# A change to a kernel

A Trainium2 kernel in raw Bass. Each change is traced through the code before it is run; then its result is given, and at the end why.

## The inputs

From the reference program:

~~~python
D_MODEL = 1024
BATCH = 1
SEQ = 512
DEPTH = 1
HEAD_DIM = 64
N_BRANCHES = 4
BRANCH_WIDTH = D_MODEL // 4
A_HEADS = BRANCH_WIDTH // HEAD_DIM
A_PATTERNS = ((128, 1), (512, 4), (2048, 16))
A_BLOCK = 128
B_HEADS = BRANCH_WIDTH // HEAD_DIM
B_LATENT = D_MODEL // 16
IDX_HEADS = 8
IDX_DIM = 32
TOPK_MAX = 256
TOPK_DIV = 4
Q_BLOCK = 128
C_HEADS = 4
C_KEY_DIM = 32
C_VAL_DIM = BRANCH_WIDTH // C_HEADS
C_GATE_RANK = 16
C_GATE_TAU = 16.0
C_CHUNK = 64
D_HEADS = 4
D_HEAD_SIZE = BRANCH_WIDTH // D_HEADS
D_DECAY_RANK = 16
D_ICLR_RANK = 16
D_GATE_RANK = 32
D_GN_EPS = 64e-5
D_IN_WIDTH = 3 * BRANCH_WIDTH + D_DECAY_RANK + D_ICLR_RANK + D_GATE_RANK
RPB_BUCKETS = 32
RPB_MAX_DIST = 2048
RPB_HEADS = A_HEADS + B_HEADS
MOE_GROUPS = 4
MOE_PER_GROUP = 8
MOE_EXPERTS = MOE_GROUPS * MOE_PER_GROUP
MOE_TOPK = 2
MOE_HIDDEN = 256
DN_ALPHA = (2 * DEPTH) ** 0.25
DN_BETA = (8 * DEPTH) ** -0.25
LN_EPS = 1e-5
IN_WIDTH = sum(w for _, w in IN_SPLITS)
DEPTH_2 = 2
GRID_W = 64
def setup_inputs(seed=0):
    out = dict(first_inputs(seed))
    for name, value in second_inputs(seed + 1).items():
        if name != "x":
            out[name + "_2"] = value
    return out
def setup_inputs(seed=0):
    import zlib
    import numpy as np
    out = dict(_drawn_inputs(seed))
    spreads = {}
    factors = {'b_kv_gain': 3.473,
     'c_norm_gain': 3.212,
     'd_w2': 3.517,
     'd_a0': 3.596,
     'd_k_k': 8.0,
     'd_k_a': 3.297,
     'd_gn_w': 4.162,
     'd_gn_b': 8.0,
     'router_g_bias': 6.278,
     'router_e_bias': 6.493,
     'norm_mem_g_2': 8.0,
     'ret_norm_g_2': 6.73,
     'pool_scale_2': 4.256,
     'na_q_norm_g_2': 8.0,
     'na_k_norm_g_2': 8.0,
     'na_rpb_2': 56.615,
     'mem_q_norm_g_2': 8.0,
     'mem_k_norm_g_2': 8.0,
     'norm_ffn_g_2': 2.965}
    for name, (base, spread) in spreads.items():
        noise = np.random.default_rng([zlib.crc32(name.encode()), seed]).standard_normal(out[name].shape)
        drawn = base * np.exp(spread * noise) if base else spread * noise
        out[name] = __import__('jax').numpy.asarray(drawn.astype(out[name].dtype))
    for name, factor in factors.items():
        out[name] = (out[name] * factor).astype(out[name].dtype)
    return out
~~~

## The kernel

This version passes the check below. Parts that the changes do not touch are left out, as marked.

~~~python
import math
from contextlib import ExitStack, contextmanager
import numpy as np
import concourse.bass as bass
from concourse import mybir
F32 = mybir.dt.float32
F32R = mybir.dt.float32r
ALU = mybir.AluOpType
ACT = mybir.ActivationFunctionType
AX = mybir.AxisListType
SEQ, D, FF, LAYERS, EXPERTS = 512, 1024, 2816, 2, 32
KT = D // 128
CHUNK = 2048
SLOTS = 2
# ... lines 15 to 21 left out
FIRST_CHUNKS = 37
MOE_CHUNKS = 3
LAYER_CHUNKS = 68
CHUNKS = FIRST_CHUNKS + EXPERTS * MOE_CHUNKS + LAYERS * LAYER_CHUNKS
ROWS = 64
OVERFLOW = 2 * (-(-(2 * SEQ // (ROWS + 1)) // 2))
BASE_PASSES, OVER_PASSES = EXPERTS // 2, OVERFLOW // 2
PASSES = BASE_PASSES + OVER_PASSES
PASS_ORDER = [("over", n // 3) if n % 3 == 2 else ("base", 2 * (n // 3) + n % 3) for n in range(PASSES)]
PLACE = {p: n for n, p in enumerate(PASS_ORDER)}
PASS_CHUNKS = 6
# ... lines 33 to 54 left out
class Kernel:
    def __init__(self, nc, dram):
        self.nc, self.dram, self.tensors = nc, dram, 0
class Order:
    def __init__(self, engine, sem):
        self.engine, self.sem, self.n = engine, sem, 0
    def __call__(self, instruction):
        instruction.then_inc(self.sem, 1)
        self.n += 1
        self.engine.wait_ge(self.sem, self.n)
class Stream:
    def __init__(self, nc, ctx, dram):
        self.dram = dram
        self.raw = ctx.enter_context(nc.sbuf_tensor("w_raw", [128, SLOTS, CHUNK], F32))
# ... lines 69 to 72 left out
        self.split = ctx.enter_context(nc.semaphore("w_split"))
# ... lines 74 to 88 left out
    def load(self, sp, upto=None):
        for c in range(self.n_loaded, self.to_load if upto is None else upto):
            if c >= SLOTS:
                sp.wait_ge(self.split, self.turn + (c - SLOTS + 1))
            sp.dma_start(self.raw[:, c % SLOTS, :], self.dram[self.turn + (self.skipped + c), :, :]).then_inc(
                self.loaded[c % SLOTS], 16)
        self.n_loaded = max(self.n_loaded, self.to_load)
    def divide(self, pool, upto=None):
        upto = self.to_split if upto is None else upto
        for c in range(self.n_split, upto):
# ... lines 99 to 102 left out
            pool.tensor_tensor(self.hi[:, s, :], self.raw[:, s, :], self.zero[:, 0:1].to_broadcast([128, CHUNK]),
                               ALU.add).then_inc(self.rounded, 1)
            pool.wait_ge(self.rounded, self.turn + (c + 1))
            pool.tensor_tensor(self.lo[:, s, :], self.raw[:, s, :], self.hi[:, s, :].bitcast(F32),
                               ALU.subtract).then_inc(self.split, 1)
        self.n_split = upto
    def round(self, act, c):
# ... lines 110 to 113 left out
        act.activation(self.hi[:, s, :], self.raw[:, s, :], ACT.Copy).then_inc(self.rounded, 1)
    def subtract(self, engine, upto=None):
        upto = self.to_split if upto is None else upto
        for c in range(self.n_split, upto):
            s = c % SLOTS
            engine.wait_ge(self.rounded, self.turn + (c + 1))
            engine.tensor_tensor(self.lo[:, s, :], self.raw[:, s, :], self.hi[:, s, :].bitcast(F32),
# ... lines 121 to 155 left out
class EarlyGates:
# ... lines 157 to 164 left out
    def load(self, sp, chunk):
        sp.dma_start(self.k.ws.raw[:, chunk % 2, :], self.k.ws.dram[self.first + chunk, :, :]).then_inc(
            self.loaded[chunk % 2], 16)
    def begin(self, sp):
        sp.dma_start(self.x[:, :, :], self.k.dram["xT"]).then_inc(self.x_in, 16)
        for chunk in range(2):
            self.load(sp, chunk)
    def fill(self, pe, n):
        if self.blocks == 0:
            pe.wait_ge(self.x_in, 16)
        for b in range(self.blocks, self.blocks + n):
# ... lines 176 to 182 left out
            mm = pe.matmul(self.k.bank[self.banks[j]][:, :], self.k.ws.raw[:, c % 2, 128 * (b % 16):128 * (b % 16) + 128],
# ... lines 184 to 214 left out
        engines = (nc.sync, nc.scalar, nc.vector, nc.tensor, nc.gpsimd)
# ... lines 216 to 233 left out
def split_start(k):
    names = ("zeroed", "consts_in", "x_in", "rounded_x", "split_x")
    def scalar(act, zeroed, consts_in, x_in, rounded_x, split_x):
        act.dma_start(k.res[:, :, :], k.dram["xT"]).then_inc(x_in, 16)
# ... lines 238 to 241 left out
        act.dma_start(k.consts[:, :], k.dram["consts"][:, 0:KEPT]).then_inc(consts_in, 16)
        act.dma_start(k.first_consts[:, :], k.dram["consts"][:, KEPT:CONSTS]).then_inc(consts_in, 16)
        act.dma_start(k.par1[:, :], k.dram["params1"]).then_inc(consts_in, 16)
        act.dma_start(k.mats1[:, :], k.dram["mats1"]).then_inc(consts_in, 16)
# ... lines 246 to 267 left out
def project(k, tiles, out, token_major, moving=None, n_moving=SEQ, first=None, aside=None):
    ws = k.ws
# ... lines 270 to 274 left out
    with stage(k, "product_ready", "product_copied", "rows_ready", "rows_copied", *first_names, *aside_names) as (
# ... lines 276 to 278 left out
        def _(sp):
            if "sync" in first_run:
                first_run["sync"](sp, *first_sems)
            if "loads" in aside_run:
                aside_run["loads"](sp, *aside_sems)
# ... lines 284 to 339 left out
def norm_programs(k, src, gain, bias, eps, mean, buffers, hi=None, lo=None, out=None, n=SEQ, loads=()):
# ... lines 341 to 345 left out
    def sync(sp, summed, mean_ready, centred, squared, square_used, log_ready, rstd_ready, scaled,
             rounded, tile_done, order, loads_in):
        for dst, from_dram in loads:
# ... lines 349 to 362 left out
    def scalar(act, summed, mean_ready, centred, squared, square_used, log_ready, rstd_ready, scaled,
# ... lines 364 to 374 left out
        if hi is not None:
            if loads:
                act.wait_ge(loads_in, 16 * len(loads))
# ... lines 378 to 381 left out
    def vector(dve, summed, mean_ready, centred, squared, square_used, log_ready, rstd_ready, scaled,
# ... lines 383 to 390 left out
        if loads:
            dve.wait_ge(loads_in, 16 * len(loads))
# ... lines 393 to 434 left out
    ws = k.ws
# ... lines 436 to 585 left out
    ws = k.ws
# ... lines 587 to 780 left out
def distance_bias(k, bias_dram, rows, tab, out):
    names = ("rows_in", "bias_ready", "bias_copied", "bias_stored")
    def loads(sp, rows_in, *_):
        sp.dma_start(rows[0:34, :], k.dram["dist_rows"]).then_inc(rows_in, 16)
        sp.dma_start(tab[0:34, :], k.dram["rpb"]).then_inc(rows_in, 16)
# ... lines 786 to 803 left out
    return names, dict(loads=loads, scalar=scalar, tensor=tensor, vector=vector)
# ... lines 805 to 927 left out
def mixers_ab(k, pj, av, bias_dram):
# ... lines 929 to 932 left out
    with memory(k, low_t=(4, 128), kv_t=(4, 128), strips=(4, STRIP)) as (lowt, kvt, strips):
# ... lines 934 to 938 left out
        units, loads = [], []
        for head in range(8):
            loads.append((strips[:, head % 4, :],
# ... lines 942 to 957 left out
        attention(k, units, [yb[:, p, :] for p in range(4)], yb[:, 4:8, :], strip_loads=loads, gates=k.gates)
# ... lines 959 to 1094 left out
def mixer_d(k, pj, av, cv):
# ... lines 1096 to 1110 left out
    with memory(k, tl=(SEQ,), zs=(2, 4)) as (tl, zs):
# ... lines 1112 to 1252 left out
        pairs = lambda rows: [rows[:, t:t + 2, :].rearrange("p a n -> p (a n)") for t in (0, 2)]
        free = cg + [wk[8], wk[9], rs[0], rs[1], low, pj[:, V, :], pj[:, V + 1, :]] + pairs(av) + pairs(cv)
# ... lines 1255 to 1271 left out
    before = lambda c, n: SETS * (c // 2) + n
# ... lines 1273 to 1438 left out
                    last = dve.tensor_tensor(ln["pq"][:, :, 0:128], ln["ed"][:, :, :], wide("ident", 4), ALU.add)
                elif n == 1:
                    for p in range(2):
                        m = bank[2 + p][:, :].rearrange("p (h g t) -> p h g t", h=2, g=2)
                        hs = slice(p, 4, 2)
                        step(dve.tensor_tensor(ln["nt"][:, hs, :], m[:, :, 0, :], wide("up", 2), ALU.mult))
                        last = dve.tensor_tensor(ln["ki"][:, hs, :], m[:, :, 1, :], wide("up_diag", 2), ALU.mult)
                        if p == 0:
                            step(last)
                elif n == 2:
                    last = dve.tensor_tensor(ln["pq"][:, :, 128:256], ln["el"][:, :, :], four(bank[0][:, :]), ALU.add)
                elif n == 3:
                    last = grow(ln["pq2"], ln["pq"], bank[2:4])
                elif n == 4:
                    last = grow(ln["pq"], ln["pq2"], bank[2:4])
                elif n == 5:
                    last = grow(ln["pq2"], ln["pq"], bank[2:4])
                elif n == 6:
                    for p in range(2):
                        last = dve.tensor_tensor(ln["bi"][:, p:4:2, :],
                                                 bank[2 + p][:, 0:256].rearrange("p (h t) -> p h t", h=2),
                                                 wide("up_diag", 2), ALU.mult)
                        if p == 0:
                            step(last)
                elif n == 7:
                    last = dve.tensor_copy(ln["s2"][:, :, :], four(bank[2][:, :]))
                elif n <= 11:
                    last = dve.tensor_tensor(ln["x"], ln["x"], four(bank[0][:, :]), ALU.add)
                elif n == 12:
                    last = dve.tensor_copy(ln["rr"].rearrange("p (h v) -> p h v", h=4)[:, 0:4:2, :],
                                           bank[1][:, 0:128].rearrange("p (h v) -> p h v", h=2))
                elif n == 13:
                    last = dve.tensor_copy(ln["uu"], bank[3][:, 0:256])
                else:
                    b = bank[2][:, 0:128].rearrange("p (a t) -> p a t", a=2)
                    if c:
                        step(dve.tensor_tensor(z[:, :, :], z[:, :, :], b, ALU.add))
                    else:
                        step(dve.tensor_copy(z[:, :, :], b))
                    step(dve.tensor_scalar(z[:, 0, :], z[:, 0, :], zs[:, 0, c:c + 1], None, ALU.mult))
                    last = dve.tensor_scalar(z[:, 1, :], z[:, 1, :], zs[:, 1, c:c + 1], None, ALU.mult)
                last.then_inc(taken[c % 2], 1)
def moe(k, gain1, bias1, gain2, bias2):
    ws = k.ws
    c0 = FIRST_CHUNKS - EARLY_CHUNKS
    expert0 = FIRST_CHUNKS
    assert ws.n_loaded == c0 and ws.n_split == c0 and ws.blocks == 16 * c0
    ws.skipped, ws.limit = EARLY_CHUNKS + EXPERTS * MOE_CHUNKS, None
    ws.plan(0)
    ws.to_load = c0 + SLOTS
    ident, ones, up, numbers = const(k, "ident"), const(k, "ones"), const(k, "up"), const(k, "count")
    route_bias = k.mats1[:, 512:548]
    four = lambda name: const(k, name).rearrange("p (q e) -> p q e", q=4)
    norm_names = norm_programs(k, k.res, gain1, bias1, k.eps[:, 0:1], True, (None,) * 5, out=k.res)[0]
    with memory(k, ring=(8, CHUNK), work=(13 * SEQ,), xt=(3, KT * 128), xtm=(4, D),
                router=(KT, 36), lg=(4, 36), pick=(4, 4), m=(4, 8), le=(4, 32), wide=(4, 32), hot=(2, 4, 32),
                gates=(2, 4), mask=(4, 32), rank=(4, 32), per=(4, 32), cmp=(OVERFLOW, 32), at=(8, 8),
                slot=(2, PASSES), weight_row=(MOE_CHUNKS, OVERFLOW), stats=(4, 12), moments=(4, 4), ids=("i", 2, PASSES),
                weight_ids=("i", MOE_CHUNKS, OVERFLOW)) as (
            ring, work, xt, xtm, router, lg, pick, m, le, wide, hot, gates, mask, rank, per, cmp, at, slot,
            weight_row, stats, moments, ids, weight_ids), \
            stage(k, "router_in", "logits_ready", "exp_ready", "best_ready", "rows_turned", "rows_out", "rows_stored",
                  "mask_ready", "ranks_ready", "places_ready", "slots_ready", "weights_placed", "ids_ready", "vector_order",
                  *(f"chunk_in{n}" for n in range(2 * PASS_CHUNKS)), "g_used", "x_cleared",
                  "x_turned", "x_low", "x_high", "silu_ready", "mixed", "turned",
                  "turned_copied", "y_ready", "y_low", "y_high", "picked_in0", "picked_in1", "picked_in2", "picked_in3", "summed_y",
                  "rstd_done", "normed", "back_turned", "res_ready", "res_ready2", "tail_square_used", "tail_log_ready", "squared_rows", "params_in", *norm_names, drained=True) as (
                block, router_in, logits_ready, exp_ready, best_ready, rows_turned, rows_out, rows_stored,
                mask_ready, ranks_ready, places_ready, slots_ready, weights_placed, ids_ready, order,
                chunk_in0, chunk_in1, chunk_in2, chunk_in3, chunk_in4, chunk_in5, chunk_in6, chunk_in7, chunk_in8,
                chunk_in9, chunk_in10, chunk_in11, g_used, x_cleared,
                x_turned, x_low, x_high, silu_ready, mixed, turned,
                turned_copied, y_ready, y_low, y_high, picked_in0, picked_in1, picked_in2, picked_in3, summed_y,
                rstd_done, normed, back_turned, res_ready, res_ready2, square_used, log_ready, squared_rows, params_in, *norm_sems):
        nrm = work[:, :].rearrange("p (a n) -> p a n", n=SEQ)
        norm = norm_programs(k, k.res, gain1, bias1, k.eps[:, 0:1], True,
                             (nrm[:, 0:2, :], nrm[:, 0:3, :], nrm[:, 3, :], nrm[:, 4, :], nrm[:, 5:13, :]),
                             out=k.res)[1]
        half_of_res = lambda a: k.res[:, 4 * a:4 * a + 4, :].rearrange("p a n -> p (a n)")
        slots = [ws.raw[:, 0, :], ws.raw[:, 1, :], *(ring[:, n, :] for n in range(8)), half_of_res(0), half_of_res(1)]
# ... lines 1519 to 1525 stand in the diff
        y_rows = [work[:, D * s:D * s + D] for s in (3, 4)]
        small = [work[:, 5 * D + 256 * s:5 * D + 256 * s + 256] for s in range(6)]
        silu, mid, hid = small[0:2], small[2:4], small[4:6]
        first_y = [ring[:, 2, 0:D], ring[:, 2, D:2 * D], x_rows[0], x_rows[1]]
        second_y = [ring[:, 0, 0:D], ring[:, 0, D:2 * D], ring[:, 1, 0:D], ring[:, 1, D:2 * D]]
        row_hot = [work[:, 3 * D + 128 * n:3 * D + 128 * n + 128] for n in range(8)]
        block_hot = [work[:, 4 * D + PASSES * n:4 * D + PASSES * n + PASSES] for n in range(8)]
        squares = [work[:, D * n:D * n + D].rearrange("p (t n) -> p t n", n=128) for n in (2, 3)]
        halves = [slice(0, SEQ), slice(SEQ, 2 * SEQ)]
        tile = lambda t: slice(128 * t, 128 * t + 128)
        side_rows = [slice(ROWS * s, ROWS * s + ROWS) for s in range(2)]
        columns_of = lambda t, side: slice(128 * t + ROWS * side, 128 * t + ROWS * side + ROWS)
        column = [n if kind == "base" else BASE_PASSES + n for kind, n in PASS_ORDER]
        last_even = PASSES - 2
        assert PASSES % 2 == 0
        def wait_chunk(engine, b, part, side):
            kind, n = PASS_ORDER[b]
            if kind == "over":
# ... lines 1544 to 1550 stand in the diff
            elif b >= 2:
                engine.wait_ge(y_ready, 2 * (b - 2) + 2)
        @block.sync
        def _(sp):
# ... lines 1555 to 1566 stand in the diff
                sp.dma_start(k.rows_dram[128 * q:128 * q + 128, :], xtm[:, q, :]).then_inc(rows_stored, 16)
            sp.wait_ge(rows_turned, 8)
# ... lines 1569 to 1575 stand in the diff
            for s in range(2):
                sp.wait_ge(scattered[s], 16 * ((PASSES + 1 - s) // 2))
            for q in range(4):
                for p, y in ((0, first_y), (1, second_y)):
                    r = SEQ * p + 128 * q
                    sp.dma_start(y[q], k.picked_dram[r:r + 128, :]).then_inc(picked_in[q], 16)
            ws.to_load = c0 + SLOTS + 1
            ws.load(sp)
            sp.dma_start(k.par2[:, :], k.dram["params2"][0, :, :]).then_inc(params_in, 16)
            sp.wait_ge(params_in, 16)
        @block.gpsimd
        def _(pool):
            weight_rows = ws.dram.rearrange("c p n -> (c p) n")
            def gather(b):
                if b < 3:
                    if b == 0:
                        pool.wait_ge(x_cleared, 1)
                        pool.wait_ge(ids_ready, 1)
                        pool.wait_ge(rows_stored, 64)
                else:
                    pool.wait_ge(x_turned, 2 * b - 4)
                pool.indirect_dma_start(x_rows[b % 3], None, k.rows_dram,
                                        bass.IndirectOffsetOnAxis(ids[:, 0, column[b]:column[b] + 1], 0),
                                        bounds_check=SEQ - 1, oob_is_err=False).then_inc(gathered[b % 3], 16)
            def load_over(b):
                for part in range(MOE_CHUNKS):
                    wait_released(pool, b, part)
                    for side in range(2):
                        o = PASS_ORDER[b][1] + OVER_PASSES * side
                        pool.indirect_dma_start(slots[buffer_of(b, part, side)], None, weight_rows,
                                                bass.IndirectOffsetOnAxis(weight_ids[:, part, o:o + 1], 0),
                                                bounds_check=128 * (expert0 + MOE_CHUNKS * EXPERTS) - 1,
                                                oob_is_err=False).then_inc(over_in[2 * part + side], 16)
            def scatter(b):
                pool.wait_ge(y_low, b + 1)
                pool.wait_ge(y_high, b + 1)
                pool.indirect_dma_start(k.picked_dram, bass.IndirectOffsetOnAxis(ids[:, 1, column[b]:column[b] + 1], 0),
                                        y_rows[b % 2], None, bounds_check=2 * SEQ - 1,
                                        oob_is_err=False).then_inc(scattered[b % 2], 16)
            for b in range(3):
                gather(b)
            pool.wait_ge(weights_placed, 1)
            for b in range(PASSES):
                if b + 3 < PASSES:
                    gather(b + 3)
                if b + 2 < PASSES and PASS_ORDER[b + 2][0] == "over":
                    load_over(b + 2)
                scatter(b)
            ws.divide(pool)
        @block.tensor
        def _(pe):
            norm["tensor_start"](pe, *norm_sems)
            pe.wait_ge(router_in, 16)
            for t in range(KT):
                norm["tensor"](pe, t, *norm_sems)
                for q in range(4):
                    last = pe.matmul(k.bank[4 + q][:, 0:36], k.res[:, t, tile(q)], router[:, t, :], start=t == 0,
                                     stop=t == KT - 1)
            last.then_inc(logits_ready, 1)
            for n in range(8):
                if n >= 2:
                    pe.wait_ge(rows_out, n - 1)
                for t in range(4):
                    last = pe.transpose(k.bank[2 + n % 2][:, tile(t)], k.res[:, 4 * (n % 2) + t, tile(n // 2)], ident)
                last.then_inc(rows_turned, 1)
            pe.wait_ge(mask_ready, 1)
            for q in range(4):
                for r in range(q):
                    pe.matmul(k.bank[0][:, 32 * q:32 * q + 32], ones, mask[:, r, :], start=r == 0, stop=False)
                pe.matmul(k.bank[0][:, 32 * q:32 * q + 32], up, mask[:, q, :], start=q == 0, stop=True)
            for q in range(4):
                last = pe.matmul(k.bank[1][:, 0:32], ones, mask[:, q, :], start=q == 0, stop=q == 3)
            last.then_inc(ranks_ready, 1)
            pe.wait_ge(places_ready, 2)
            for n in range(8):
                last = pe.matmul(k.bank[4][:, 0:PASSES], row_hot[n], block_hot[n], start=n == 0, stop=n == 7)
            last.then_inc(slots_ready, 1)
            def gate_up(b):
                out = k.bank[b % 2]
                for part in range(2):
                    for side in range(2):
                        wait_chunk(pe, b, part, side)
                    pe.wait_ge((x_low, x_high)[part], b + 1)
                    for t in range(4 * part, 4 * part + 4):
                        for side in range(2):
                            g = slots[buffer_of(b, part, side)]
                            last = pe.matmul(out[side_rows[side], :], xt[:, b % 3, columns_of(t, side)],
                                             g[:, SEQ * (t % 4):SEQ * (t % 4) + SEQ], start=t == 0, stop=t == KT - 1)
                    last.then_inc(g_used, 1)
# ... lines 1665 to 1673 left out
            def down(b):
                pe.wait_ge(turned_copied, b + 1)
                for side in range(2):
                    wait_chunk(pe, b, 2, side)
# ... lines 1678 to 1680 left out
                for half in range(2):
                    for u in range(2):
                        for side in range(2):
                            d = slots[buffer_of(b, 2, side)]
                            last = pe.matmul(k.bank[4 + half][side_rows[side], :], hid[b % 2][:, columns_of(u, side)],
# ... lines 1686 to 1723 left out
        def _(act):
# ... lines 1725 to 1727 left out
            def rows_low(b):
                act.wait_ge(x_turned, 2 * b + 1)
                if b >= 3:
                    act.wait_ge(g_used, 2 * (b - 3) + 1)
# ... lines 1732 to 1748 left out
            for b in range(PASSES):
                act.wait_ge(g_used, 2 * b + 2)
# ... lines 1751 to 1788 left out
        def _(dve):
# ... lines 1790 to 1830 left out
            rk, ob, ex, turn, row, blk, side, spans = (at[:, j, :] for j in range(8))
# ... lines 1832 to 1864 left out
            step(dve.tensor_scalar(side, blk, float(BASE_PASSES), None, ALU.is_ge))
# ... lines 1866 to 1868 left out
            step(dve.tensor_tensor(row, row, side, ALU.add))
            step(dve.scalar_tensor_tensor(blk, side, -float(BASE_PASSES), blk, ALU.mult, ALU.add))
# ... lines 1871 to 1891 left out
            for part in range(MOE_CHUNKS):
                step(dve.tensor_scalar(weight_row[:, part, :], owner, 128.0 * MOE_CHUNKS,
                                       128.0 * (expert0 + part) + NOWHERE, ALU.mult, ALU.add))
            dve.tensor_scalar(weight_ids[:, :, :], weight_row[:, :, :], const(k, "ids")[:, 0:1], None, ALU.add).then_inc(
                weights_placed, 1)
            def rows_high(b):
                dve.wait_ge(x_turned, 2 * b + 2)
                if b >= 3:
                    dve.wait_ge(g_used, 2 * (b - 3) + 2)
# ... lines 1901 to 1935 left out
def prepare(k, i, par, eps, pj, rv, nv, mk, mv, work, lgam, bias_dram):
    ws = k.ws
# ... lines 1938 to 1943 left out
    tables = k.dram["tables"]
# ... lines 1945 to 1954 left out
    with memory(k, made=(2, 512), tab=(60,), rcol=(4,), region=(4 * n_pad,), memh=("r", KT, 256),
# ... lines 1956 to 1959 left out
        half_names, halves = halve_programs(k, lambda t: par("mix", t), lambda engine, t: None)
        with stage(k, "mats_in", "mem_in", "tables_in", "strips_in", "share_in", "tab_in", "sel_in0", "sel_in1",
# ... lines 1962 to 1975 left out
            def select_rows(engine, c):
                engine.dma_start(made[64:96, c % 2, :], k.dram["na_rows"][:, 512 * c:512 * c + 512]).then_inc(
                    sel_in[c % 2], 16)
            @block.sync
            def _(sp):
                sp.dma_start(region[:, 0:2048], k.dram["memT"].rearrange("p t n -> p (t n)")).then_inc(mem_in, 16)
                sp.dma_start(tab[64:96, :], k.dram["na_rpb"][i, :, :]).then_inc(tab_in, 16)
# ... lines 1983 to 1986 left out
                sp.dma_start(k.mats2[:, :], k.dram["mats2"][i, :, :]).then_inc(mats_in, 16)
# ... lines 1988 to 2262 left out
def retention(k, pj, rv, decays, loads):
    with memory(k, wsc=(2, 4, SEQ)) as wsc:
        with stage(k, "scores_ready", "scores_used", "out_ready", "out_copied", "silu_done", "loads_in") as (
                block, scores_ready, scores_used, out_ready, out_copied, silu_done, loads_in):
            @block.sync
            def _(sp):
                for dst, src in loads:
                    sp.dma_start(dst, src).then_inc(loads_in, 16)
                sp.wait_ge(loads_in, 16 * len(loads))
# ... lines 2272 to 2320 left out
def layer(k, i, bias_dram, out):
    par = lambda n, j=0: k.par2[:, P2[n] + j:P2[n] + j + 1]
    eps = k.eps[:, 1:2]
    with memory(k, yb=(KT, SEQ)) as k.yb:
# ... lines 2325 to 2349 left out
        merge_and_feed_forward(k, lambda t: par("ffn", t), lambda t: par("mix", t), eps,
                               k.dram["params2"][i + 1, :, :], out)
def merge_and_feed_forward(k, gain, next_gain, eps, next_params, out):
    ws = k.ws
# ... lines 2354 to 2356 left out
    with memory(k, ha=("r", nf, SEQ), hb=("r", nf, SEQ)) as (fh, fl):
        yh, yl, mh, ml = fh[:, 0:KT, :], fh[:, KT:2 * KT, :], fl[:, 0:KT, :], fl[:, KT:2 * KT, :]
        sig, part, silu = k.yb[:, 0:3, :], k.yb[:, 3:5, :], k.yb[:, 5:7, :]
# ... lines 2360 to 2378 left out
        with stage(k, "gate_ready", "gate_scaled", "sigmoid_ready", "branch_ready", "banks_free", "branch_rounded",
# ... lines 2380 to 2390 left out
            halves = halve_programs(k, gain, lambda engine, t: engine.wait_ge(out_added, t + 1))[1]
            next_halves = halve_programs(k, next_gain, lambda engine, t: engine.wait_ge(down_added, t + 1))[1]
# ... lines 2393 to 2541 left out
    ws = k.ws
# ... lines 2543 to 2548 left out
def build(nc, dram):
    with ExitStack() as ctx:
        k = Kernel(nc, dram)
        k.bank = [ctx.enter_context(nc.psum_tensor(f"bank{b}", [128, 512], F32)) for b in range(8)]
        k.ws = Stream(nc, ctx, dram["weights"])
        k.gathered = [ctx.enter_context(nc.semaphore(f"gathered{n}")) for n in range(3)]
        k.over_in = [ctx.enter_context(nc.semaphore(f"over_in{n}")) for n in range(PASS_CHUNKS)]
# ... lines 2556 to 2566 left out
        k.ws.limit = PROJECT_CHUNKS
        k.rstd = k.mats1[:, 0:SEQ]
        with halves_of_activations(k), memory(k, yb=(KT, SEQ), first_consts=(CONSTS - KEPT,)) as (k.yb, k.first_consts):
# ... lines 2570 to 2581 left out
            with halves_of_weights(k):
                merge(k, ALPHA, k.dram["xT"], EARLY, gate_dram, tail)
# ... lines 2584 to 2589 left out
        for i in range(LAYERS):
            layer(k, i, grid_dram, k.dram["outT"] if i == LAYERS - 1 else None)
# ... lines 2592 to 2772 left out
def kernel(**inputs):
# ... lines 2774 to 2777 left out
    dram = {k: nc.dram_tensor(k, x.shape, F32, kind="ExternalInput").ap() for k, x in arrays.items()}
    dram["outT"] = nc.dram_tensor("outT", (128, 8, SEQ), F32, kind="ExternalOutput").ap()
    build(nc, dram)
# ... lines 2781 to 2783 left out
~~~

## The check

Each version is built for the chip and then run in the instruction-level simulator with its race detector on. The run must end, and the outputs must be finite and agree with the reference within bounds. A version can fail by a data race, a semaphore race, a deadlock, NaN or inf, wrong values, a read of memory that it has not written, or a refusal by the build. The simulator fills memory that was never written with NaN and refuses most reads of bytes that still belong to an earlier tile.

## Change 1, to the kernel above

~~~diff
--- before.py
+++ after.py
@@ -1519,7 +1519,8 @@
         chunk_in = [chunk_in0, chunk_in1, chunk_in2, chunk_in3, chunk_in4, chunk_in5, chunk_in6, chunk_in7, chunk_in8,
                     chunk_in9, chunk_in10, chunk_in11]
         over_in = k.over_in
-        buffer_of = lambda b, part, side: PASS_CHUNKS * (b % 2) + 2 * part + side
+        buffer_of = lambda b, part, side: PASS_CHUNKS * (b % 2) + (2 * side + part if part < 2 else 4 + side)
+        pairs = {0: ws.raw[:, 0:2, :], 2: ring[:, 0:2, :], 6: ring[:, 4:6, :], 8: ring[:, 6:8, :]}
         gathered, scattered = k.gathered, k.scattered
         picked_in = [picked_in0, picked_in1, picked_in2, picked_in3]
         x_rows = [work[:, D * s:D * s + D] for s in range(3)]
@@ -1544,7 +1545,7 @@
                 engine.wait_ge(over_in[2 * part + side], 16 * (n + 1))
             else:
                 loads = sum(PASS_ORDER[a][0] == "base" for a in range(b % 2, b + 1, 2))
-                engine.wait_ge(chunk_in[buffer_of(b, part, side)], 16 * loads)
+                engine.wait_ge(chunk_in[buffer_of(b, 0 if part < 2 else 2, side)], 16 * loads)
         def wait_released(engine, b, part):
             if b >= 2 and part < 2:
                 engine.wait_ge(g_used, 2 * (b - 2) + part + 1)
@@ -1555,12 +1556,15 @@
             def load(b, part):
                 wait_released(sp, b, part)
                 for side in range(2):
-                    e = PASS_ORDER[b][1] + BASE_PASSES * side
-                    n = buffer_of(b, part, side)
-                    sp.dma_start(slots[n], ws.dram[expert0 + MOE_CHUNKS * e + part, :, :]).then_inc(chunk_in[n], 16)
+                    c = expert0 + MOE_CHUNKS * (PASS_ORDER[b][1] + BASE_PASSES * side)
+                    n = buffer_of(b, 0 if part < 2 else 2, side)
+                    if part < 2:
+                        sp.dma_start(pairs[n], ws.dram[c:c + 2, :, :].rearrange("c p n -> p c n")).then_inc(chunk_in[n], 16)
+                    else:
+                        sp.dma_start(slots[n], ws.dram[c + 2, :, :]).then_inc(chunk_in[n], 16)
             sp.dma_start(router[:, :, :], k.dram["router"]).then_inc(router_in, 16)
             assert PASS_ORDER[0][0] == PASS_ORDER[1][0] == "base"
-            for b, part in ((0, 0), (0, 1), (0, 2), (1, 0), (1, 1)):
+            for b, part in ((0, 1), (0, 2), (1, 1)):
                 load(b, part)
             for q in range(4):
                 sp.wait_ge(rows_out, 2 * q + 2)
@@ -1569,7 +1573,7 @@
             load(1, 2)
             for b in range(2, PASSES):
                 if PASS_ORDER[b][0] == "base":
-                    for part in range(MOE_CHUNKS):
+                    for part in (1, 2):
                         load(b, part)
             sp.wait_ge(g_used, 2 * last_even + 1)
             ws.load(sp)
~~~

### Trace

1. The diff, hunk by hunk.
   - `buffer_of` becomes `6*(b%2) + (2*side+part)` for parts 0 and 1, and `6*(b%2) + 4 + side` for part 2. `pairs` adds two-chunk views over `ws.raw` and `ring`.
   - `wait_chunk` for a base pass waits on the semaphore indexed by `buffer_of(b, 0 if part < 2 else 2, side)`.
   - `load` on sync issues one two-chunk DMA per side for parts 0 and 1, and one single-chunk DMA for part 2.
   - The initial loads become `(0,1),(0,2),(1,1)`.
   - The pass loop uses parts `(1, 2)`. The lines `sp.wait_ge(g_used, 2 * last_even + 1)` and `ws.load(sp)` are context and stay unchanged.

2. Slot map. `slots` is raw0, raw1, ring0 to ring7, res half 0, res half 1.
   - Old even pass: part 0 used slots 0 and 1 (raw0, raw1), part 1 used 2 and 3, part 2 used 4 and 5.
   - New even pass: part 0 uses slots 0 and 2 (raw0, ring0), part 1 uses slots 1 and 3 (raw1, ring1), part 2 uses 4 and 5.
   - New odd pass: part 0 uses 6 and 8, part 1 uses 7 and 9, part 2 uses 10 and 11.
   - Do the views in `pairs` match? Key 0 is raw 0:2 = slots 0,1. Key 2 is ring 0:2 = slots 2,3. Key 6 is ring 4:6 = slots 6,7. Key 8 is ring 6:8 = slots 8,9. All match.

3. Shapes and sources of the pair DMA. `ws.dram[c:c+2]` rearranged is [128, 2, 2048], and the destination is [128, 2, 2048]. Partition is dim 0 on the SBUF side, as the Trainium skill page on DMA requires. With e = 31, c = 37 + 93 = 130, and c+2 = 132 is below CHUNKS = 37+96+136 = 269. Chunk c+0 lands in the part 0 slot and c+1 in the part 1 slot, which is what `gate_up` reads through `slots[buffer_of(b, part, side)]`. The values are right.

4. Are the counts right? Each base pass adds 16 to the semaphore with index 0 or 2 (even) or 6 or 8 (odd), and 16 to 4,5 or 10,11. For b = 0, `loads` is 1 and the wait is 16. For b = 4 (4%3 = 1, base), the even passes 0 and 4 are base while 2 is over, so the wait is 32, after two DMAs. Part 1 repeats the same wait, already met. Can a later increment meet an earlier wait? The next pair load first waits for `g_used` at `2*(b-2)+2`, which comes after both parts of pass b-2 have waited and run. That closes it.

5. Release of pair buffers within the loop. `load(b, 1)` calls `wait_released(sp, b, 1)`, which waits `g_used >= 2(b-2)+2`. For b = 3 that is 4, both parts of pass 1. For b = 22 that is 42, both parts of pass 20. Both chunks of each pair are therefore free before they are overwritten.

6. Overflow loads. `load_over(2)` part 0 waits for `g_used >= 1` and writes slots 0 and 2, which pass 0 part 0 has read. Part 1 waits for 2 and writes slots 1 and 3. The pair DMA of pass 0 had fully landed before PE began, since PE waits 16 on each side. The remaining part 1 reads are in slots 1 and 3, disjoint from the part 0 gathers. Base pass 4 then overwrites after `g_used >= 6`, and PE waited on `over_in` before that. Rows skipped as out of bounds still hold data written by an earlier pass: slots 0 to 5 were filled by pass 0, 6 to 11 by passes 1 and 3. This closes.

7. Initial loads. `(0,1)` fills slots 0 to 3, `(0,2)` fills 4 and 5, `(1,1)` fills 6 to 9: the same bytes as the old five calls. `load(1, 2)` still follows `sp.wait_ge(rows_turned, 8)`, so `k.res` is not overwritten early. No removed wait matters here.

8. The tail of sync. The pass count: 1024//65 = 15, so OVERFLOW = 16, OVER_PASSES = 8, BASE_PASSES = 16, PASSES = 24, `last_even` = 22. Pass 22 has 22%3 = 1, so it is base, and pass 23 is over and is loaded by pool. The last loads on sync are `load(22, 1)` (waits `g_used >= 42`) and `load(22, 2)` (waits `y_ready >= 42`). Then comes `sp.wait_ge(g_used, 45)` followed by `ws.load(sp)`.

9. What does `g_used >= 45` mean? `gate_up` adds 1 after each part. After 22 passes the count is 44, and 45 is part 0 of pass 22. Part 0 reads slots 0 and 2. Part 1 of pass 22 side 0 reads slot 1, which is `ws.raw[:, 1, :]`, and its matmuls end only at 46. In the old map raw0 and raw1 were both part 0 buffers, so 45 freed both.

10. What does `ws.load` write? `to_load = c0 + SLOTS`, and `n_loaded == c0` was asserted before `ws.plan(0)`, whose body is left out. The loop runs c = c0 and c0+1, whose slots `c % 2` cover raw0 and raw1. Its only inner wait is `sp.wait_ge(self.split, self.turn + (c - SLOTS + 1))`. With `n_split == c0` asserted, those splits are from the earlier stage, and `ws.divide(pool)` here runs after all scatters. So this wait adds no order against pass 22 part 1.

11. Does anything else order the DMA into raw1 with PE? The PE matmuls of part 1 wait on `chunk_in[0]`, `chunk_in[2]` and `x_high`, none of which the DMA waits on. The Trainium skill's overview says engines run independently and synchronise only through semaphores. The DMA into raw1 and the eight-tile part's reads `g[:, SEQ * (t % 4):...]` of slot 1 for t = 4..7 are unordered, at least from count 45 to 46. Pass 23 does not touch the raw slots and does not matter.

12. Weighing. Build shapes, counts and in-loop releases hold. The one fault is the handover of raw1 to the stream at `2 * last_even + 1`, one count early under the new map. It depends on no input data, and a race detector sees a write and reads of the same SBUF bytes with no ordering edge. Wrong weights could follow, but the unordered access is met first. The forecast is a data race on `ws.raw[:, 1, :]`.

Verdict before the run: it fails with a data race (chance of passing: 4 in 100).

### Result

The version failed with a data race.

~~~text
RaceCondition: Single-core race (core 0)
WRITE(w_raw) without proper synchronization with prior op READ(w_raw) which is PE instruction #3173, but this WRITE is only synchronized with PE instructions through #3172. The current op is SDMA packets on HWDGE queue of SP (qSPDynamicHW) engines 0,1,2,3,4,5,6,7,8,9,10,11,12,13,14,15 (#137 on engine 0).
Prior Instruction I-7386 :  PE Matmult wait:S[x_high]>=23 out=[dt.float32@bank0_set:[[512, 64], [1, 512]]] in=[dt.float32@w_raw_set+2048:[[4096, 128], [1, 512]], dt.float32@xt_62_set+1536:[[3072, 128], [1, 64]]] start_tensor_calc=False stop_tensor_calc=False tile_size=(128, 64) tile_position=(0, 0) 
Current Instruction I-5751 :  SP DMACopy wait:S[w_split]>=26 out=[dt.float32@w_raw_set+2048:[[4096, 128], [1, 2048]]] in=[dt.float32@weights_set+34865152:[[2048, 128], [1, 2048]]] queue=qSPDynamicHW mode=Copy oob_is_err=True cce_op=AluOpType.bypass single_packet=False ant_dge_precooked=True  update:S[w_loaded1]+=16
~~~

## Trying a fix

Steps 9 to 11 found this. The READ waits `x_high` >= 23, so it is pass 22 part 1, at `w_raw_set+2048`, slot 1. The WRITE, updating `w_loaded1`, is `ws.load(sp)` behind `2 * last_even + 1` = 45. It needs 46, the count after that part's last matmul.

~~~diff
--- before.py
+++ after.py
@@ -1576,5 +1576,5 @@
                     for part in (1, 2):
                         load(b, part)
-            sp.wait_ge(g_used, 2 * last_even + 1)
+            sp.wait_ge(g_used, 2 * last_even + 2)
             ws.load(sp)
             for s in range(2):
~~~

At `g_used` 46 both parts of pass 22 have read `ws.raw`, so the two stream loads follow every read of slots 0 and 1. Pass 23 uses slots 6 to 11, and its increments come later from the same engine. No pass needs these stream loads, so the longer wait closes no cycle. The remaining risk is a second fault in the pair semaphores or views, which recount correctly. Chance of passing: 93 in 100.

The patched version passed the check.

The pass confirms that the handover was the only fault the check met; the patched version was not run on a chip. The patch cures the fault and keeps the whole change. It gives up only the freedom of `ws.raw[:, 0, :]` from count 45, and the stream fills slot 1 first, so one wait serves both loads. The printed code shows no other place to mend.

## Why change 1 failed

A release count must cover the last read of every buffer it frees. Under the old map part 0 alone read both raw slots, which protected this line. The Trainium skill's TensorE page has matmuls complete in program order, so the count after part 1 suffices.

A chip could be harmed too, since the DMA's data may land in slot 1 before the matmuls have read it. No chip run shows it.

The trace in hindsight. The forecast was right, by the right cause. Steps 8 to 11 decided it.

One phrase is false. Step 11 says "the eight-tile part's reads": part 1 covers four tiles, t = 4 to 7, on two sides, and only side 0's four matmuls read slot 1.

The body of `ws.plan` is left out, so step 10 rested on the asserts. The printed wait of 26 on `w_split` and the message's PE bound agree with it. The patched version's pass settles for the checker that the pair loads, counts and in-loop releases of steps 2 to 7 hold.

To carry over. When a change renumbers which buffer serves which part of a pass, recount every wait that releases those buffers, including the unchanged handover after the loop to another user of the same memory.
